# A change to a kernel

A Trainium2 kernel in Tile for eight cores. Each change is traced through the code before it is run; then its result is given, and at the end why.

## The inputs

From the reference program:

~~~python
D_MODEL = 1024
BATCH = 1
SEQ = 1024
DEPTH = 2
GRID_W = 64
CTX_LEN = 256
BLOCK = 128
RNN_WIDTH = D_MODEL
RNN_HEADS = RNN_WIDTH // 128
RNN_HEAD_DIM = RNN_WIDTH // RNN_HEADS
CONV_W = 4
CONV_LEFT = CONV_W // 2
LRU_C = 8.0
CMLP_WIDTH = D_MODEL // 2
CMLP_GROUPS = 4
CHUNK = 128
HEAD_DIM = 64
C_Q_HEADS = D_MODEL // (2 * HEAD_DIM)
C_KV_HEADS = C_Q_HEADS // 4
D_Q_HEADS = D_MODEL // (2 * HEAD_DIM)
D_KV_HEADS = D_Q_HEADS // 4
WINDOW = 128
ROPE_THETA = 10000.0
NEG_INF = -1e30
FFN_HIDDEN = -(-8 * D_MODEL // (3 * 256)) * 256
EVEN_SPLITS = (RNN_WIDTH, RNN_WIDTH, CMLP_WIDTH, CMLP_WIDTH)
EVEN_IN = sum(EVEN_SPLITS)
EVEN_MIX = RNN_WIDTH + CMLP_WIDTH
Q_SPLITS = (C_Q_HEADS * HEAD_DIM, D_Q_HEADS * HEAD_DIM)
KV_SPLITS = (C_KV_HEADS * HEAD_DIM, C_KV_HEADS * HEAD_DIM, D_KV_HEADS * HEAD_DIM, D_KV_HEADS * HEAD_DIM)
Q_COLS = sum(Q_SPLITS)
ODD_SPLITS = Q_SPLITS + KV_SPLITS
ODD_IN = sum(ODD_SPLITS)
ODD_MIX = Q_COLS
~~~

The reference program's inputs, by name, type and shape, before any split over the cores:

~~~text
x: bfloat16 [1, 1024, 1024]
c: bfloat16 [1, 1024]
ctx: bfloat16 [1, 256, 1024]
c_ctx: bfloat16 [1024]
ada_w: bfloat16 [2, 1024, 6144]
ada_b: bfloat16 [2, 6144]
ln1_g: bfloat16 [2, 1024]
ln1_b: bfloat16 [2, 1024]
ln2_g: bfloat16 [2, 1024]
ln2_b: bfloat16 [2, 1024]
ffn_w_in: bfloat16 [2, 1024, 5632]
ffn_w_out: bfloat16 [2, 2816, 1024]
ev_w_in: bfloat16 [1, 1024, 3072]
ev_w_out: bfloat16 [1, 1536, 1024]
rg_conv_w: bfloat16 [1, 4, 1024]
rg_conv_b: bfloat16 [1, 1024]
rg_gate_w: bfloat16 [1, 2, 2, 8, 128, 128]
rg_gate_b: bfloat16 [1, 2, 2, 1024]
rg_lambda: bfloat16 [1, 2, 1024]
cm_w_s: bfloat16 [1, 4, 128, 128]
cm_b_s: bfloat16 [1, 4, 128]
od_w_in: bfloat16 [1, 1024, 1536]
od_w_out: bfloat16 [1, 1024, 1024]
qn_g: bfloat16 [1, 64]
kn_g: bfloat16 [1, 64]
sink: bfloat16 [1, 8]
~~~

## The kernel

This version passes the check below. Parts that the changes do not touch are left out, as marked.

~~~python
import numpy as np
import ml_dtypes
import concourse.bass as bass
import concourse.tile as tile
from concourse import mybir
F32 = mybir.dt.float32
BF = mybir.dt.bfloat16
ACT = mybir.ActivationFunctionType
ALU = mybir.AluOpType
AX = mybir.AxisListType
GROUPS = [list(range(8))]
ALL = ("core_a", "core_b", "hbm")
ALPHA = float((2.0 * 2) ** 0.25)
EPS = 1e-6
NEG = -1e30
NF = 22
def input_shard_spec():
    return {
        "rg_conv_w": (None, None, ALL),
        "rg_conv_b": (None, ALL),
        "rg_gate_w": (None, None, None, ALL, None, None),
        "rg_gate_b": (None, None, None, ALL),
        "rg_lambda": (None, None, ALL),
    }
def _rope_tables():
    nf = 16
    row = np.repeat(np.arange(16, dtype=np.float32), 64)
    col = np.tile(np.arange(64, dtype=np.float32), 16)
    inv = (10000.0 ** (-np.arange(nf, dtype=np.float32) / nf)).astype(np.float32)
    ang = np.stack([row[:, None] * inv, col[:, None] * inv], axis=1).astype(np.float32)
    c, s = np.cos(ang), np.sin(ang)
    ct = np.stack([c, c], axis=2).reshape(1024, 64)
    st = np.stack([-s, s], axis=2).reshape(1024, 64)
    return np.concatenate([ct, st], axis=1).astype(np.float32)
def kernel(tc, ins, outs):
    nc = tc.nc
    PE, DVE, AC, PO, SP = nc.tensor, nc.vector, nc.scalar, nc.gpsimd, nc.sync
    pid = nc.partition_id()
    out = outs[0]
    rope_d = nc.inline_tensor(_rope_tables(), name="rope_tab")
    ident_d = nc.inline_tensor(np.eye(128).astype(ml_dtypes.bfloat16), name="ident_tab")
    identf_d = nc.inline_tensor(np.eye(16).astype(np.float32), name="identf_tab")
    q_i = np.arange(128)[:, None]
    k_i = np.arange(128)[None, :]
    mk = np.zeros((8, 128, 3, 128), np.float32)
    for c in range(8):
        mk[c, :, 0, :] = np.where(k_i >= q_i, 0.0, NEG) if c > 0 else NEG
        mk[c, :, 2, :] = np.where(k_i <= q_i, 0.0, NEG) if c < 7 else NEG
    mask_d = nc.inline_tensor(mk.astype(ml_dtypes.bfloat16), name="mask_tab")
    smat = np.where((np.arange(128)[:, None] % 32) == (np.arange(128)[None, :] % 32), 0.25, 0.0)
    smat_d = nc.inline_tensor(smat.astype(np.float32), name="smat_tab")
    x, ctx = ins["x"], ins["ctx"]
    ada_w, ada_b = ins["ada_w"], ins["ada_b"]
    evw, odw = ins["ev_w_in"], ins["od_w_in"]
    import contextlib
    stack = contextlib.ExitStack()
    with stack:
        P = stack.enter_context(tc.sbuf_pool(name="persist", bufs=1))
        W = stack.enter_context(tc.sbuf_pool(name="wts", bufs=8))
        LN = stack.enter_context(tc.sbuf_pool(name="lnr", bufs=4))
        XP = stack.enter_context(tc.sbuf_pool(name="xp", bufs=2))
        Z1 = stack.enter_context(tc.sbuf_pool(name="z1", bufs=1))
        Z = stack.enter_context(tc.sbuf_pool(name="zpool", bufs=1))
        psA = stack.enter_context(tc.psum_pool(name="psA", bufs=4))
        psY = stack.enter_context(tc.psum_pool(name="psY", bufs=2))
        psT = stack.enter_context(tc.psum_pool(name="psT", bufs=2))
        def pa(name="pa"):
            return psA.tile([128, 512], F32, name=name, tag="pa")
        def pt(dt=BF, name="pt"):
            return psT.tile([128, 1024 if dt == BF else 512], dt, name=name, tag="pt")
        def w8(shape, name):
            return W.tile(shape, BF, name=name, tag="w8")
        crow = P.tile([16, 128], BF, name="crow")
        SP.dma_start(out=crow[0:8, :], in_=ins["c"][0, :].rearrange("(k p) -> k p", p=128))
        SP.dma_start(out=crow[8:16, :], in_=ins["c_ctx"][:].rearrange("(k p) -> k p", p=128))
        ident = P.tile([128, 128], BF, name="ident")
        AC.dma_start(out=ident[:], in_=ident_d[:, :])
        identf = P.tile([16, 16], F32, name="identf")
        AC.dma_start(out=identf[:], in_=identf_d[:, :])
        ada1 = w8([128, 8, 256], "ada1")
        SP.dma_start(out=ada1[:], in_=ada_w[0, :, bass.ds(pid * 256, 256)].rearrange("(k p) c -> p k c", p=128))
        M0P = tc.sbuf_pool(name="mix0", bufs=1)
        M0 = M0P.__enter__()
        adab16 = M0.tile([2, 1536], BF, name="adab16")
        AC.dma_start(out=adab16[:, 0:256], in_=ada_b[0:1, bass.ds(pid * 256, 256)].to_broadcast([2, 256]))
        xt_c = w8([128, 2, 1024], "xt_c")
        SP.dma_start(out=xt_c[:], in_=ctx[0].rearrange("(t p) d -> p t d", p=128))
        xt_l = []
        for i in range(2):
            t = w8([128, 4, 1024], "xt_l")
            SP.dma_start(out=t[:], in_=x[0, i * 512:(i + 1) * 512, :].rearrange("(t p) d -> p t d", p=128))
            xt_l.append(t)
        wxg = w8([128, 8, 256], "wxg")
        SP.dma_start(out=wxg[:, :, 128:256], in_=evw[0, :, bass.ds(pid * 128 + 1024, 128)].rearrange("(k p) c -> p k c", p=128))
        SP.dma_start(out=wxg[:, :, 0:128], in_=evw[0, :, bass.ds(pid * 128, 128)].rearrange("(k p) c -> p k c", p=128))
        prow = P.tile([11, 128], BF, name="prow")
        AC.dma_start(out=prow[0:4, :], in_=ins["rg_conv_w"][0])
        AC.dma_start(out=prow[4:5, :], in_=ins["rg_conv_b"][:, :])
        AC.dma_start(out=prow[5:9, :], in_=ins["rg_gate_b"][0].rearrange("a b c -> (a b) c"))
        AC.dma_start(out=prow[9:11, :], in_=ins["rg_lambda"][0])
        gw = P.tile([128, 4, 128], BF, name="gw")
        AC.dma_start(out=gw[:], in_=ins["rg_gate_w"][0, :, :, 0].rearrange("a b i j -> i (a b) j"))
        lnrow = P.tile([48, 128], BF, name="lnrow")
        for n, (nm, l) in enumerate((("ln1_g", 0), ("ln1_b", 0), ("ln2_g", 0), ("ln2_b", 0), ("ln1_g", 1), ("ln1_b", 1))):
            PO.dma_start(out=lnrow[n * 8:(n + 1) * 8, :], in_=ins[nm][l].rearrange("(k p) -> k p", p=128))
        wuv = []
        for i in range(2):
            t = w8([128, 8, 512], "wuv")
            SP.dma_start(out=t[:], in_=evw[0, :, 2048 + 512 * i:2560 + 512 * i].rearrange("(k p) c -> p k c", p=128))
            wuv.append(t)
        wu, wv = wuv
        wug = w8([128, 8, 128], "wug")
        grp = pid % 4
        chk = pid // 4
        SP.dma_start(out=wug[:], in_=evw[0, :, bass.ds(grp * 128 + 2048, 128)].rearrange("(k p) c -> p k c", p=128))
        wsr = P.tile([128, 5, 128], BF, name="wsr")
        SP.dma_start(out=wsr[:, 0:4, :], in_=ins["cm_w_s"][0].rearrange("g p q -> p g q"))
        SP.dma_start(out=wsr[:, 4:5, :], in_=ins["cm_w_s"][0, bass.ds(grp, 1)].rearrange("g p q -> p g q"))
        bsr = P.tile([1, 5, 128], BF, name="bsr")
        SP.dma_start(out=bsr[0:1, 0:4, :], in_=ins["cm_b_s"][0:1])
        SP.dma_start(out=bsr[0:1, 4:5, :], in_=ins["cm_b_s"][0:1, bass.ds(grp, 1)])
        ada2 = w8([128, 8, 512], "ada2")
        SP.dma_start(out=ada2[:], in_=ada_w[0, :, bass.ds(pid * 512 + 2048, 512)].rearrange("(k p) c -> p k c", p=128))
        ada3 = []
        for i in range(2):
            t = w8([128, 8, 384], "ada3")
            SP.dma_start(out=t[:], in_=ada_w[1, :, bass.ds(pid * 768 + 384 * i, 384)].rearrange("(k p) c -> p k c", p=128))
            ada3.append(t)
        PO.dma_start(out=adab16[:, 256:768], in_=ada_b[0:1, bass.ds(pid * 512 + 2048, 512)].to_broadcast([2, 512]))
        PO.dma_start(out=adab16[:, 768:1536], in_=ada_b[1:2, bass.ds(pid * 768, 768)].to_broadcast([2, 768]))
        xo = P.tile([128, 1024], BF, name="xo")
        SP.dma_start(out=xo[:], in_=x[0, bass.ds(pid * 128, 128), :])
        co = P.tile([128, 2, 128], BF, name="co")
        for q in range(4):
            AC.dma_start(out=co[32 * q:32 * q + 32], in_=ctx[0, bass.ds(pid * 32, 32), :].rearrange("t (h q c) -> q t h c", h=2, q=4)[q])
        evo = []
        for i in range(3):
            t = w8([128, 4, 1024], "evo")
            SP.dma_start(out=t[:], in_=ins["ev_w_out"][0, i * 512:(i + 1) * 512, :].rearrange("(k p) c -> p k c", p=128))
            evo.append(t)
        smat_t = P.tile([128, 128], F32, name="smat_t")
        PO.dma_start(out=smat_t[:], in_=smat_d[:, :])
        epst = P.tile([128, 1], F32, name="epst")
        DVE.memset(epst[:], EPS)
        ones_r = P.tile([1, 128], BF, name="ones_r")
        DVE.memset(ones_r[:], 1.0)
        scrow = P.tile([16, 128], BF, name="scrow")
        AC.activation(scrow[:], crow[:], ACT.Silu)
        tps = pt()
        PE.transpose(tps[:, 0:16], scrow[:], ident[0:16, 0:16])
        sT = P.tile([128, 2, 8], BF, name="sT")
        DVE.tensor_copy(sT[:].rearrange("p a b -> p (a b)"), tps[:, 0:16])
# ... lines 153 to 155 left out
        arow1 = P.tile([2, 256], F32, name="arow1")
        DVE.tensor_tensor(arow1[:], aps[0:2, 0:256], adab16[:, 0:256], ALU.add)
        ag1 = P.tile([16, 256], F32, name="ag1")
        with tc.collective(replica_groups=GROUPS, shared_outs=[ag1[:]], sems=1) as cc:
            inc = cc.remote_dma_broadcast_einops(ag1[:], arow1[:], remote_sem=cc.sems[0], repeat="R p c -> S (R p) c")
            cc.wait_inc(cc.sems[0], inc, acquire=[ag1[:]])
        MBP = tc.sbuf_pool(name="mixb", bufs=11)
        MB = MBP.__enter__()
        xT = M0.tile([128, 8, 1280], BF, name="xT")
# ... lines 165 to 177 left out
        prm = P.tile([128, 11], F32, name="prm")
# ... lines 179 to 181 left out
        lnT = P.tile([128, 6, 8], F32, name="lnT")
        DVE.tensor_copy(lnT[:].rearrange("p a b -> p (a b)"), tps[:, 0:48])
        lam = prm[:, 9:11]
        sp1 = P.tile([128, 2], F32, name="sp1")
        AC.activation(sp1[:], lam, ACT.Abs)
        sp2 = P.tile([128, 2], F32, name="sp2")
        AC.activation(sp2[:], sp1[:], ACT.Exp, scale=-1.0)
        sp3 = P.tile([128, 2], F32, name="sp3")
        AC.activation(sp3[:], sp2[:], ACT.Ln, bias=1.0)
        sp4 = P.tile([128, 2], F32, name="sp4")
        DVE.tensor_scalar(sp4[:], lam, -1.0, 0.0, ALU.mult, ALU.max)
        kp = P.tile([128, 2], F32, name="kp")
        DVE.tensor_tensor(kp[:], sp3[:], sp4[:], ALU.add)
        DVE.tensor_scalar(kp[:], kp[:], 8.0, None, ALU.mult)
        kn = P.tile([128, 2], F32, name="kn")
        DVE.tensor_scalar(kn[:], kp[:], -1.0, None, ALU.mult)
        dg = P.tile([128, 4, 128], BF, name="dg")
        for j in range(4):
            DVE.tensor_scalar(dg[:, j, :], ident[:], prm[:, j:j + 1], None, ALU.mult)
        wsT = P.tile([128, 5, 128], BF, name="wsT")
# ... lines 202 to 208 left out
        m1 = P.tile([128, 2, 16], F32, name="m1")
        DVE.tensor_copy(m1[:].rearrange("p v (r j) -> p v r j", j=2), mps[:, 0:32].rearrange("p (j r v) -> p v r j", j=2, v=2))
        m1s = P.tile([128, 2, 8], F32, name="m1s")
# ... lines 212 to 215 left out
        aoT = M0.tile([128, 8, 128], BF, name="aoT")
        DVE.tensor_copy(aoT[:], xT[:, :, bass.ds(pid * 128 + 256, 128)])
        acT = M0.tile([128, 8, 128], BF, name="acT")
        DVE.tensor_copy(acT[:], xT[:, :, bass.ds(chk * 128, 128)])
        SEG = ((0, 256), (256, 512), (768, 512))
        xrp = MB.tile([128, 1286], BF, name="xrp", tag="b")
        for c0, c1 in ((0, 2), (258, 261), (1285, 1286)):
            DVE.memset(xrp[:, c0:c1], 0.0)
        PADO = (2, 261, 773)
# ... lines 225 to 230 left out
        xc = MB.tile([128, 1280], BF, name="xc", tag="b")
# ... lines 232 to 239 left out
        for d in range(2):
            rg = MB.tile([128, 1280], BF, name=f"rg{d}", tag="b")
            ig = MB.tile([128, 1280], BF, name=f"ig{d}", tag="b")
# ... lines 243 to 247 left out
            th = MB.tile([128, 1280], BF, name=f"th{d}", tag="b")
# ... lines 249 to 251 left out
        gg = MB.tile([128, 1280], BF, name="gg", tag="b")
# ... lines 253 to 271 left out
        uT = M0.tile([128, 512], BF, name="uT")
        AC.activation(uT[:], ups[:], ACT.Gelu_apprx_tanh)
        vg = M0.tile([128, 512], F32, name="vg")
        AC.activation(vg[:], vps[:], ACT.Gelu_apprx_tanh)
        vcg = M0.tile([128, 512], F32, name="vcg")
        AC.activation(vcg[:], vcps[:], ACT.Gelu_apprx_tanh)
        ucT = M0.tile([128, 128], BF, name="ucT")
        AC.activation(ucT[:], ucps[:, 0:128], ACT.Gelu_apprx_tanh)
        for d in range(2):
            rg, ig, th = sgs[d]
            aa = M0.tile([128, 1280], F32, name=f"aa{d}")
            AC.activation(aa[:], rg[:], ACT.Exp, scale=kn[:, d:d + 1])
            a2 = MB.tile([128, 1280], BF, name=f"a2{d}", tag="b")
# ... lines 285 to 287 left out
        def stats(dst, src_list, nm):
            st = M0.tile([128, len(src_list), 6], F32, name=nm + "s")
            for i, s_ in enumerate(src_list):
                DVE.bn_stats(st[:, i, :], s_)
            DVE.bn_aggr(dst, st[:].rearrange("p a b -> p (a b)"))
        mvv = M0.tile([128, 2, 2], F32, name="mvv")
        stats(mvv[:, 0, :], [vg[:]], "bv")
        stats(mvv[:, 1, :], [vcg[:]], "bvc")
        rsv = M0.tile([128, 2], F32, name="rsv")
        AC.activation(rsv[:], mvv[:, :, 1], ACT.Sqrt, bias=epst[:])
        DVE.reciprocal(rsv[:], rsv[:])
        for d in range(2):
# ... lines 300 to 302 left out
            h = MB.tile([128, 1280], BF, name=f"h{d}", tag="b")
# ... lines 304 to 309 left out
        vn = M0.tile([128, 512], BF, name="vn")
        DVE.tensor_scalar(vn[:], vg[:], mvv[:, 0, 0:1], rsv[:, 0:1], ALU.subtract, ALU.mult)
        vcn = M0.tile([128, 128], BF, name="vcn")
# ... lines 313 to 317 left out
        gmT = M0.tile([128, 4, 128], BF, name="gmT")
# ... lines 319 to 322 left out
        a2i = M0.tile([128, 8, 192], BF, name="a2i")
# ... lines 324 to 326 left out
        rec = MB.tile([128, 1280], BF, name="rec", tag="b")
# ... lines 328 to 330 left out
        a2o = M0.tile([128, 8, 192], BF, name="a2o")
        with tc.collective(replica_groups=GROUPS, shared_outs=[a2o[:]], sems=1) as cc:
            inc = cc.remote_dma_broadcast_einops(a2o[:], a2i[:], remote_sem=cc.sems[0], rearrange="R p S f -> S p R f")
            cc.wait_inc(cc.sems[0], inc, acquire=[a2o[:]])
        arow2 = M0.tile([2, 1280], BF, name="arow2")
        for off, n, wt in ((0, 512, ada2), (512, 384, ada3[0]), (896, 384, ada3[1])):
# ... lines 337 to 340 left out
        ag2b = M0.tile([16, 1280], BF, name="ag2b")
        with tc.collective(replica_groups=GROUPS, shared_outs=[ag2b[:]], sems=1, stream="s2") as cc:
            inc = cc.remote_dma_broadcast_einops(ag2b[:], arow2[:], remote_sem=cc.sems[0], repeat="R p c -> S (R p) c")
            cc.wait_inc(cc.sems[0], inc, acquire=[ag2b[:]])
        mps = pt(BF)
        for j in range(10):
            PE.transpose(mps[:, j * 16:(j + 1) * 16], ag2b[:, j * 128:(j + 1) * 128], ident[0:16, 0:16])
        m2 = P.tile([128, 2, 32], F32, name="m2")
        DVE.tensor_copy(m2[:].rearrange("p v (r j) -> p v r j", j=4), mps[:, 0:64].rearrange("p (j r v) -> p v r j", j=4, v=2))
        m3 = P.tile([128, 2, 48], F32, name="m3")
        DVE.tensor_copy(m3[:].rearrange("p v (r j) -> p v r j", j=6), mps[:, 64:160].rearrange("p (j r v) -> p v r j", j=6, v=2))
        AB = {}
        def make_ab(key, sh, sc, g, b):
            A = P.tile([128, 8], F32, name=f"A{key}")
            DVE.scalar_tensor_tensor(A[:], sc, 1.0, g, ALU.add, ALU.mult)
            B = P.tile([128, 8], F32, name=f"B{key}")
            DVE.scalar_tensor_tensor(B[:], sc, 1.0, b, ALU.add, ALU.mult)
            DVE.tensor_tensor(B[:], B[:], sh, ALU.add)
            AB[key] = (A, B)
# ... lines 360 to 363 left out
        def bcast_cols(name, l, m, ctxv):
# ... lines 365 to 376 left out
            if not ctxv:
                t = P.tile([128, 1024], BF, name=name)
# ... lines 379 to 386 left out
            t = P.tile([128, 2, 128], BF, name=name)
# ... lines 388 to 402 left out
        def ln_rows(nm, l):
            t = LN.tile([128, 1024], BF, name=f"{nm}_{l}", tag="lnr")
            AC.dma_start(out=t[:], in_=ins[nm][l:l + 1, :].to_broadcast([128, 1024]))
            return t
        def ln_rows_c(nm, l):
            t = P.tile([128, 2, 128], BF, name=f"{nm}c_{l}")
            for q in range(4):
                AC.dma_start(out=t[32 * q:32 * q + 32], in_=ins[nm][l].rearrange("(h q c) -> q h c", h=2, q=4)[q:q + 1].to_broadcast([32, 2, 128]))
            return t
        def z_half(z, st, hf, yps, g, hres, first):
            sl = slice(hf * 512, (hf + 1) * 512)
            t = Z.tile([128, 512], F32, name="zt", tag="zt")
            DVE.tensor_tensor(t[:], yps[:], g[:, sl], ALU.mult)
            if first:
                DVE.scalar_tensor_tensor(z[:, sl], hres[:, sl], ALPHA, t[:], ALU.mult, ALU.add)
            else:
                DVE.tensor_tensor(z[:, sl], hres[:, sl], t[:], ALU.add)
            DVE.bn_stats(st[:, hf, :], z[:, sl])
        def ln_finish(z, st, zn):
            mv = Z.tile([128, 2], F32, name="mv", tag="mv")
            DVE.bn_aggr(mv[:], st[:].rearrange("p a b -> p (a b)"))
            rs = Z.tile([128, 1], F32, name="rs", tag="rs")
            AC.activation(rs[:], mv[:, 1:2], ACT.Sqrt, bias=epst[:])
            DVE.reciprocal(rs[:], rs[:])
            for hf in range(2):
                sl = slice(hf * 512, (hf + 1) * 512)
                DVE.tensor_scalar(zn[:, sl], z[:, sl], mv[:, 0:1], rs[:], ALU.subtract, ALU.mult)
        def lat_transposed(zn, key, dstT):
            A, B = AB[key]
            ps = pt()
            for k in range(8):
                PE.transpose(ps[:, k * 128:(k + 1) * 128], zn[:, k * 128:(k + 1) * 128], ident[:])
            for k in range(8):
                if k % 2 == 0:
                    DVE.tensor_scalar(dstT[:, k, 0:128], ps[:, k * 128:(k + 1) * 128], A[:, k:k + 1], B[:, k:k + 1], ALU.mult, ALU.add)
                else:
                    AC.activation(dstT[:, k, 0:128], ps[:, k * 128:(k + 1) * 128], ACT.Identity, bias=B[:, k:k + 1], scale=A[:, k:k + 1])
        def residual(zn, gname, bname, l, hres):
            g = ln_rows(gname, l)
            b = ln_rows(bname, l)
            PO.tensor_tensor(hres[:], zn[:], g[:], ALU.mult)
            PO.tensor_tensor(hres[:], hres[:], b[:], ALU.add)
            PO.tensor_scalar(hres[:], hres[:], ALPHA, 0.0, ALU.mult, ALU.add)
        def ctx_ln(yps, g, hres, first, key, dstT, off):
            z = Z.tile([128, 256], F32, name="zc", tag="zc")
# ... lines 448 to 453 left out
            st = Z.tile([128, 6], F32, name="cst", tag="cst")
            DVE.bn_stats(st[:], z[:])
            mv = Z.tile([128, 2], F32, name="cmv", tag="cmv")
# ... lines 457 to 460 left out
            ms = Z.tile([128, 2], F32, name="cms", tag="cms")
            DVE.tensor_copy(ms[:], sp[:, 0:2])
            vr = Z.tile([128, 1], F32, name="cvr", tag="cvr")
# ... lines 464 to 467 left out
            zn = Z.tile([128, 256], BF, name="znc", tag="znc")
            DVE.tensor_scalar(zn[:], z[:], ms[:, 0:1], vr[:], ALU.subtract, ALU.mult)
            A, B = AB[key]
# ... lines 471 to 473 left out
            tmp = Z.tile([128, 8, 32], F32, name="ctmp", tag="ctmp")
# ... lines 475 to 477 left out
        gcs = M0.tile([128, 4, 32], BF, name="gcs")
        DVE.tensor_copy(gcs[:], a2o[:, bass.ds(chk * 4, 4), 160:192])
        def evo_k(k):
            return evo[k // 4][:, k % 4, :]
        x2T = XP.tile([128, 8, 160], BF, name="x2T", tag="x")
        yc = psY.tile([128, 512], F32, name="yc", tag="y")
# ... lines 484 to 490 left out
        zl = Z1.tile([128, 1024], F32, name="zl", tag="z")
        stl = P.tile([128, 2, 6], F32, name="stl")
        for hf in range(2):
            y = psY.tile([128, 512], F32, name="yl", tag="y")
# ... lines 495 to 501 left out
        zn1 = Z1.tile([128, 1024], BF, name="zn1", tag="zn")
        ln_finish(zl, stl, zn1)
        lat_transposed(zn1, "f0l", x2T)
        hres = P.tile([128, 1024], F32, name="hres")
        residual(zn1, "ln1_g", "ln1_b", 0, hres)
        hc = P.tile([128, 2, 128], F32, name="hc")
# ... lines 508 to 514 left out
        HP = stack.enter_context(tc.sbuf_pool(name="hid", bufs=1))
        SGP = stack.enter_context(tc.sbuf_pool(name="sgp", bufs=3))
        fin, fout = ins["ffn_w_in"], ins["ffn_w_out"]
        def load_ffn(l):
            wi, wo = [], []
            for i in range(11):
# ... lines 521 to 531 left out
        def ffn_in(wi, xx, n, hid):
            for i in range(11):
                gp, up = pa("gp"), pa("up")
                for ps, u in ((gp, 0), (up, 1)):
                    for fi in range(2):
                        for k in range(8):
                            c0 = u * 256 + fi * 128
                            PE.matmul(ps[:, fi * n:(fi + 1) * n], wi[i][:, k, c0:c0 + 128], xx[:, k, 0:n], start=(k == 0), stop=(k == 7))
                sg = SGP.tile([128, 320], BF, name="sg", tag="sg")
                AC.activation(sg[:, 0:2 * n], gp[:, 0:2 * n], ACT.Silu)
                DVE.tensor_tensor(hid[:, 2 * i:2 * i + 2, :].rearrange("p a b -> p (a b)"), sg[:, 0:2 * n], up[:, 0:2 * n], ALU.mult)
        def wo_f(wo, hf, f):
            return wo[hf * 3 + f // 8][:, f % 8, :]
        wi0, wo0 = load_ffn(0)
# ... lines 546 to 556 left out
        hid0 = HP.tile([128, NF, 160], BF, name="hid0", tag="hid")
        ffn_in(wi0, x2T, 160, hid0)
        x3T = XP.tile([128, 8, 160], BF, name="x3T", tag="x")
        zl2 = Z1.tile([128, 1024], F32, name="zl2", tag="z")
        stl2 = P.tile([128, 2, 6], F32, name="stl2")
        def lat_half(wo, hid, hf):
            y = psY.tile([128, 512], F32, name="yl", tag="y")
            for f in range(NF):
                PE.matmul(y[:], hid[:, f, 0:128], wo_f(wo, hf, f), start=(f == 0), stop=(f == NF - 1))
            return y
# ... lines 567 to 569 left out
        for f in range(NF):
            for hf in range(2):
                for q in range(4):
                    PE.matmul(yc[32 * q:32 * q + 32, hf * 128:(hf + 1) * 128], hid0[:, f, 128:160], wo_f(wo0, hf, f)[:, q * 128:(q + 1) * 128],
                              start=(f == 0 and hf == 0), stop=(f == NF - 1), tile_position=(0, 32 * q), skip_group_check=True)
        ctx_ln(yc, g2c0, hc, False, "m1c", x3T, 128)
        AT = stack.enter_context(tc.sbuf_pool(name="attn", bufs=1))
        KT = AT.tile([65, 4, 1280], BF, name="KT")
        kg = AT.tile([128, 64], BF, name="kg")
        AC.dma_start(out=kg[:], in_=ins["kn_g"][0:1, :].to_broadcast([128, 64]))
        qg = AT.tile([128, 64], BF, name="qg")
        AC.dma_start(out=qg[:], in_=ins["qn_g"][0:1, :].to_broadcast([128, 64]))
        rope = AT.tile([128, 2, 64], F32, name="rope")
        AC.dma_start(out=rope[:], in_=rope_d[bass.ds(pid * 128, 128), :].rearrange("p (a b) -> p a b", a=2))
        mask = AT.tile([128, 3, 128], BF, name="mask")
        AC.dma_start(out=mask[:], in_=mask_d[bass.ds(pid, 1)].rearrange("a p t k -> (a p) t k"))
        snk = AT.tile([128, 8], BF, name="snk")
        AC.dma_start(out=snk[:], in_=ins["sink"][0:1, :].to_broadcast([128, 8]))
        snkf = AT.tile([128, 8], F32, name="snkf")
        PO.tensor_copy(snkf[:], snk[:])
        def swap16(ap):
            return ap.rearrange("p (a b c) -> p a b c", a=2, b=2)[:, :, ::-1, :]
        tabs = {}
        for nm, g in (("q", qg), ("k", kg)):
            ca = AT.tile([128, 64], F32, name="ca" + nm)
            PO.tensor_tensor(ca[:], rope[:, 0, :], g[:], ALU.mult)
            sa = AT.tile([128, 64], F32, name="sa" + nm)
            gs = AT.tile([128, 64], F32, name="gs" + nm)
# ... lines 598 to 600 left out
        tabs["n"] = (rope[:, 0, :], rope[:, 1, :])
        kvc = pa("kvc")
        for k in range(8):
            for q in range(4):
                PE.matmul(kvc[32 * q:32 * q + 32, 0:128], x3T[:, k, 128:160], wkv[:, k, q * 128:(q + 1) * 128],
                          start=(k == 0), stop=(k == 7), tile_position=(0, 32 * q))
        kvcs = AT.tile([128, 128], BF, name="kvcs")
        DVE.tensor_copy(kvcs[32:128, :], kvc[32:128, 0:128]) if False else None
        AC.copy(kvcs[:], kvc[:, 0:128])
        sqc = AT.tile([32, 128], F32, name="sqc")
        AC.activation(sqc[:], kvc[0:32, 0:128], ACT.Square)
        ssc = AT.tile([32, 2], F32, name="ssc")
        DVE.tensor_reduce(ssc[:], sqc[:].rearrange("p (h d) -> p h d", h=2), AX.X, ALU.add)
        AC.activation(ssc[:], ssc[:], ACT.Sqrt, bias=epst[0:32, :], scale=1.0 / 64)
        DVE.reciprocal(ssc[:], ssc[:])
        for h in range(2):
            DVE.scalar_tensor_tensor(kvcs[0:32, h * 64:(h + 1) * 64], kvc[0:32, h * 64:(h + 1) * 64], ssc[:, h:h + 1], kg[0:32, :], ALU.mult, ALU.mult)
        kcs = AT.tile([64, 4, 32], BF, name="kcs")
        for b, p0 in enumerate((0, 64)):
            kcp = pt()
            for j in range(2):
                PE.transpose(kcp[0:64, j * 32:(j + 1) * 32], kvcs[p0:p0 + 32, j * 64:(j + 1) * 64], ident[p0:p0 + 32, p0:p0 + 32])
            DVE.tensor_copy(kcs[:, 2 * b:2 * b + 2, :].rearrange("p a b -> p (a b)"), kcp[0:64, 0:64])
        vcd = nc.dram_tensor("vcd", [32, 256], BF)
        PO.dma_start(out=vcd[:, 0:128], in_=kvcs[32:64, :])
        PO.dma_start(out=vcd[:, 128:256], in_=kvcs[96:128, :])
        vcg_d = nc.dram_tensor("vcg_d", [256, 256], BF)
        kcr = AT.tile([64, 8, 4, 32], BF, name="kcr")
        with tc.collective(replica_groups=GROUPS, shared_outs=[kcr[:], vcg_d[:, :]], sems=2) as cc:
            inc = cc.remote_dma_broadcast_einops(kcr[:], kcs[:], remote_sem=cc.sems[0], repeat="R p a c -> S p R a c")
            cc.wait_inc(cc.sems[0], inc, acquire=[kcr[:]])
            inc = cc.remote_dma_broadcast_einops(vcg_d[:, :], vcd[:, :], remote_sem=cc.sems[1], repeat="R t c -> S (R t) c")
            cc.wait_inc(cc.sems[1], inc, acquire=[vcg_d[:, :]])
        y = lat_half(wo0, hid0, 1)
        z_half(zl2, stl2, 1, y, g2l0, hres, False)
        zn2 = Z1.tile([128, 1024], BF, name="zn2", tag="zn")
        ln_finish(zl2, stl2, zn2)
        lat_transposed(zn2, "m1l", x3T)
        residual(zn2, "ln2_g", "ln2_b", 0, hres)
        PO.memset(KT[64:65], 1.0)
        for j in range(4):
            PO.tensor_copy(KT[0:64, j, 0:256].rearrange("p (r c) -> p r c", r=8), kcr[:, :, j, :])
        VC = AT.tile([128, 2, 4, 65], BF, name="VC")
        PO.memset(VC[:, :, :, 64:65], 1.0)
        for t in range(2):
            AC.dma_start(out=VC[:, t, :, 0:64], in_=vcg_d[t * 128:(t + 1) * 128, :].rearrange("p (j d) -> p j d", j=4))
        def proj(wt, nm):
            ps = pa(nm)
            for k in range(8):
                PE.matmul(ps[:], x3T[:, k, 0:128], wt[:, k, :], start=(k == 0), stop=(k == 7))
            return ps
        def rms(ps, c0, nh, nm):
            sq = AT.tile([128, nh * 64], F32, name="sq" + nm)
            AC.activation(sq[:], ps[:, c0:c0 + nh * 64], ACT.Square)
            ss = AT.tile([128, nh], F32, name="ss" + nm)
            DVE.tensor_reduce(ss[:], sq[:].rearrange("p (h d) -> p h d", h=nh), AX.X, ALU.add)
            AC.activation(ss[:], ss[:], ACT.Sqrt, bias=epst[:], scale=1.0 / 64)
            DVE.reciprocal(ss[:], ss[:])
            return ss
        def rope_apply(dst, ps, c0, nh, tab, rs, nm):
            ca, sa = tabs[tab]
            xn = AT.tile([128, nh, 64], F32, name="xn" + nm)
            src = ps[:, c0:c0 + nh * 64].rearrange("p (h d) -> p h d", h=nh)
            if rs is not None:
                DVE.tensor_tensor(xn[:], src, rs[:].unsqueeze(2).to_broadcast([128, nh, 64]), ALU.mult)
            else:
                AC.copy(xn[:], src)
            t1 = AT.tile([128, nh, 64], F32, name="t1" + nm)
            DVE.tensor_tensor(t1[:], xn[:], ca.unsqueeze(1).to_broadcast([128, nh, 64]), ALU.mult)
            t2 = AT.tile([128, nh, 64], F32, name="t2" + nm)
            v4 = lambda ap: ap.rearrange("p h (a b c) -> p (h a) b c", a=2, b=2)
            for b in range(2):
                xs = xn[:].rearrange("p h (a b c) -> p h a b c", a=2, b=2)[:, :, :, 1 - b, :]
                so = t2[:].rearrange("p h (a b c) -> p h a b c", a=2, b=2)[:, :, :, b, :]
                sv = sa.rearrange("p (a b c) -> p a b c", a=2, b=2)[:, :, b, :].unsqueeze(1).to_broadcast([128, nh, 2, 16])
                PO.tensor_tensor(so, xs, sv, ALU.mult)
            DVE.tensor_tensor(dst, t1[:], t2[:], ALU.add)
        kvp = proj(wkv, "kvp")
        krs = rms(kvp, 0, 2, "k")
        kn_ = AT.tile([128, 4, 64], BF, name="kn_")
        rope_apply(kn_[:, 0:2, :], kvp, 0, 2, "k", krs, "ck")
        rope_apply(kn_[:, 2:4, :], kvp, 256, 2, "n", None, "dk")
        vl = AT.tile([128, 4, 65], BF, name="vl")
        DVE.memset(vl[:, :, 64:65], 1.0)
        for b in range(2):
            AC.copy(vl[:, 2 * b:2 * b + 2, 0:64], kvp[:, 128 + 256 * b:256 + 256 * b].rearrange("p (h d) -> p h d", h=2))
        kps = pt()
        for j in range(4):
            PE.transpose(kps[0:64, j * 128:(j + 1) * 128], kn_[:, j, :], ident[:])
        kls = AT.tile([64, 4, 128], BF, name="kls")
        DVE.tensor_copy(kls[:].rearrange("p a b -> p (a b)"), kps[0:64, 0:512])
        klr = AT.tile([64, 8, 4, 128], BF, name="klr")
        VL = AT.tile([128, 8, 4, 65], BF, name="VL")
        with tc.collective(replica_groups=GROUPS, shared_outs=[klr[:], VL[:]], sems=2) as cc:
            inc = cc.remote_dma_broadcast_einops(klr[:], kls[:], remote_sem=cc.sems[0], repeat="R p a c -> S p R a c")
            cc.wait_inc(cc.sems[0], inc, acquire=[klr[:]])
            inc = cc.remote_dma_broadcast_einops(VL[:], vl[:], remote_sem=cc.sems[1], repeat="R p a c -> S p R a c")
            cc.wait_inc(cc.sems[1], inc, acquire=[VL[:]])
        QT = AT.tile([65, 2, 8, 128], BF, name="QT")
        for b, (wt, tab, nm) in enumerate(((wcq, "q", "cq"), (wdq, "n", "dq"))):
            qp = proj(wt, "qp" + nm)
            rs = rms(qp, 0, 8, nm) if b == 0 else None
            qn = AT.tile([128, 8, 64], BF, name="qn" + nm)
            rope_apply(qn[:], qp, 0, 8, tab, rs, nm)
            qps = pt()
            for h in range(8):
                PE.transpose(qps[0:64, h * 128:(h + 1) * 128], qn[:, h, :], ident[:])
            AC.mul(QT[0:64, b].rearrange("p a b -> p (a b)"), qps[0:64, :], 0.125)
        KW = AT.tile([65, 2, 3, 128], BF, name="KW")
        VW = AT.tile([128, 3, 2, 65], BF, name="VW")
        PO.memset(KW[64:65], 1.0)
        slots = ((pid * 7) // 8, pid, 7 - ((7 - pid) * 7) // 8)
        for t, sl in enumerate(slots):
            DVE.tensor_copy(KW[0:64, :, t, :], klr[:, bass.ds(sl, 1), 2:4, :].rearrange("p o j c -> p (o j) c"))
            DVE.tensor_copy(VW[:, t, :, :], VL[:, bass.ds(sl, 1), 2:4, :].rearrange("p o j c -> p (o j) c"))
        for j in range(2):
            DVE.tensor_copy(KT[0:64, j, 256:1280].rearrange("p (r c) -> p r c", r=8), klr[:, :, j, :])
        mx = AT.tile([128, 2, 8, 3], F32, name="mx")
        nm_ = AT.tile([128, 2, 8], BF, name="nm_")
        for h in range(8):
            kv = h // 4
            ps = pa("smw")
            PE.matmul(ps[:, 0:384], QT[0:64, 1, h, :], KW[0:64, kv, :, :], start=True, stop=False)
            PE.matmul(ps[:, 0:384], ident[:], mask[:], start=False, stop=True)
            DVE.reduce_max(mx[:, 1, h, 0:1], ps[:, 0:384], AX.X)
            ps = pa("smc")
            PE.matmul(ps[:, 0:256], QT[0:64, 1, h, :], KT[0:64, 2 + kv, 0:256], start=True, stop=True)
            DVE.reduce_max(mx[:, 1, h, 1:2], ps[:, 0:256], AX.X)
        DVE.tensor_copy(mx[:, 1, :, 2], snkf[:])
        for h in range(8):
            kv = h // 4
            for t, (o, n) in enumerate(SEG):
                ps = pa("smg")
                PE.matmul(ps[:, 0:n], QT[0:64, 0, h, :], KT[0:64, kv, o:o + n], start=True, stop=True)
                DVE.reduce_max(mx[:, 0, h, t:t + 1], ps[:, 0:n], AX.X)
        O = AT.tile([128, 2, 8, 64], BF, name="O")
        esk = AT.tile([128, 8], F32, name="esk")
        PT = stack.enter_context(tc.sbuf_pool(name="ptp", bufs=6))
        for b in (1, 0):
            DVE.reduce_max(nm_[:, b, :], mx[:, b], AX.X, negate=True)
            if b == 1:
                DVE.tensor_tensor(esk[:], snkf[:], nm_[:, 1, :], ALU.add)
                AC.activation(esk[:], esk[:], ACT.Exp)
            for kv in range(2):
                rp = pa("rp")
                for h in range(4):
                    PE.matmul(rp[64:65, h * 128:(h + 1) * 128], nm_[:, b, 4 * kv + h:4 * kv + h + 1], ident[:], start=True, stop=True, tile_position=(0, 64))
                AC.copy(QT[64:65, b, 4 * kv:4 * kv + 4, :].rearrange("p a b -> p (a b)"), rp[64:65, :])
            for kv in range(2):
                oacc = psY.tile([128, 512], F32, name="oacc", tag="y")
                qrhs = QT[:, b, 4 * kv:4 * kv + 4, :].rearrange("p a b -> p (a b)")
                tiles = [(KT[:, 2 * b + kv, t * 128:(t + 1) * 128], VC[:, t, 2 * b + kv, :], None) for t in range(2)]
                if b == 0:
                    tiles += [(KT[:, kv, 256 + r * 128:256 + (r + 1) * 128], VL[:, r, kv, :], None) for r in range(8)]
                else:
                    tiles += [(KW[:, kv, t, :], VW[:, t, kv, :], {0: 0, 2: 2}.get(t)) for t in range(3)]
                for i, (kt, vt, mi) in enumerate(tiles):
                    sp = pa("sT")
                    PE.matmul(sp[:], kt, qrhs, start=True, stop=(mi is None))
                    if mi is not None:
                        PE.matmul(sp[:].rearrange("p (h q) -> p h q", h=4), mask[:, mi, :], ident[:].unsqueeze(1).to_broadcast([128, 4, 128]), start=False, stop=True)
                    pT = PT.tile([128, 512], BF, name="pT", tag="pT")
                    AC.activation(pT[:], sp[:], ACT.Exp)
                    for h in range(4):
                        PE.matmul(oacc[:, h * 65:(h + 1) * 65], pT[:, h * 128:(h + 1) * 128], vt, start=(i == 0 and h == 0), stop=(i == len(tiles) - 1), skip_group_check=True)
                ov = oacc[:, 0:260].rearrange("p (h d) -> p h d", h=4)
                den = AT.tile([128, 4], F32, name=f"den{b}{kv}")
                if b == 1:
                    DVE.tensor_tensor(den[:], ov[:, :, 64], esk[:, 4 * kv:4 * kv + 4], ALU.add)
                    DVE.reciprocal(den[:], den[:])
                else:
                    DVE.reciprocal(den[:], ov[:, :, 64])
                DVE.tensor_tensor(O[:, b, 4 * kv:4 * kv + 4, :], ov[:, :, 0:64], den[:].unsqueeze(2).to_broadcast([128, 4, 64]), ALU.mult)
        OT = AT.tile([128, 8, 128], BF, name="OT")
        ops = pt()
        of = O[:].rearrange("p b h d -> p (b h d)")
        for k in range(8):
            PE.transpose(ops[:, k * 128:(k + 1) * 128], of[:, k * 128:(k + 1) * 128], ident[:])
        DVE.tensor_copy(OT[:, 0:4, :].rearrange("p a b -> p (a b)"), ops[:, 0:512])
        AC.copy(OT[:, 4:8, :].rearrange("p a b -> p (a b)"), ops[:, 512:1024])
        wi1, wo1 = load_ffn(1)
        x4T = XP.tile([128, 8, 128], BF, name="x4T", tag="x")
        zl3 = Z1.tile([128, 1024], F32, name="zl3", tag="z")
        stl3 = P.tile([128, 2, 6], F32, name="stl3")
        for hf in range(2):
            y = psY.tile([128, 512], F32, name="yl", tag="y")
            for k in range(8):
                PE.matmul(y[:], OT[:, k, :], odo[k // 4][:, k % 4, hf * 512:(hf + 1) * 512], start=(k == 0), stop=(k == 7))
            z_half(zl3, stl3, hf, y, g1l1, hres, False)
        zn3 = Z1.tile([128, 1024], BF, name="zn3", tag="zn")
        ln_finish(zl3, stl3, zn3)
        lat_transposed(zn3, "f1l", x4T)
        residual(zn3, "ln1_g", "ln1_b", 1, hres)
        lg, lb = ln_rows("ln2_g", 1), ln_rows("ln2_b", 1)
        hid1 = HP.tile([128, NF, 128], BF, name="hid1", tag="hid")
        ffn_in(wi1, x4T, 128, hid1)
        zl4 = Z1.tile([128, 1024], F32, name="zl4", tag="z")
        stl4 = P.tile([128, 2, 6], F32, name="stl4")
        for hf in range(2):
            y = lat_half(wo1, hid1, hf)
            z_half(zl4, stl4, hf, y, g2l1, hres, False)
        zf = zl4
        ln_finish(zl4, stl4, zf)
        ob = Z1.tile([128, 1024], BF, name="ob", tag="zn")
        for hf in range(2):
            sl = slice(hf * 512, (hf + 1) * 512)
            DVE.tensor_tensor(zf[:, sl], zf[:, sl], lg[:, sl], ALU.mult)
            DVE.tensor_tensor(ob[:, sl], zf[:, sl], lb[:, sl], ALU.add)
        obd = nc.dram_tensor("obd", [1024, 1024], BF)
        with tc.collective(replica_groups=GROUPS, shared_outs=[obd[:, :]], sems=1) as cc:
            inc = cc.remote_dma_broadcast_einops(obd[:, :], ob[:], remote_sem=cc.sems[0], repeat="R p c -> S (R p) c")
            cc.wait_inc(cc.sems[0], inc, acquire=[obd[:, :]])
        SP.dma_start(out=out[0], in_=obd[:, :])
~~~

## The check

Each version is built for the chip and then run in the instruction-level simulator with its race detector on. The run must end, and the outputs must be finite and agree with the reference within bounds. A version can fail by a data race, a semaphore race, a deadlock, NaN or inf, wrong values, a read of memory that it has not written, or a refusal by the build. The simulator fills memory that was never written with NaN and refuses most reads of bytes that still belong to an earlier tile. Tile gives a tile its slot at its first write; tiles of one tag take their slots in the order in which the code first writes them, while other ready work may be reordered; a deadlock over slots is found when the kernel is built.

## Change 1, to the kernel above

~~~diff
--- before.py
+++ after.py
@@ -3,6 +3,7 @@
 import concourse.bass as bass
 import concourse.tile as tile
 from concourse import mybir
+from concourse.libnrt import PhysicalAddress, get_dma_mask_from_physical, logical_to_physical_core_id
 F32 = mybir.dt.float32
 BF = mybir.dt.bfloat16
 ACT = mybir.ActivationFunctionType
@@ -717,52 +718,63 @@
             DVE.tensor_copy(KT[0:64, j, 256:1280].rearrange("p (r c) -> p r c", r=8), klr[:, :, j, :])
         mx = AT.tile([128, 2, 8, 3], F32, name="mx")
         nm_ = AT.tile([128, 2, 8], BF, name="nm_")
-        for h in range(8):
-            kv = h // 4
-            ps = pa("smw")
-            PE.matmul(ps[:, 0:384], QT[0:64, 1, h, :], KW[0:64, kv, :, :], start=True, stop=False)
-            PE.matmul(ps[:, 0:384], ident[:], mask[:], start=False, stop=True)
-            DVE.reduce_max(mx[:, 1, h, 0:1], ps[:, 0:384], AX.X)
-            ps = pa("smc")
-            PE.matmul(ps[:, 0:256], QT[0:64, 1, h, :], KT[0:64, 2 + kv, 0:256], start=True, stop=True)
-            DVE.reduce_max(mx[:, 1, h, 1:2], ps[:, 0:256], AX.X)
         DVE.tensor_copy(mx[:, 1, :, 2], snkf[:])
-        for h in range(8):
-            kv = h // 4
-            for t, (o, n) in enumerate(SEG):
-                ps = pa("smg")
-                PE.matmul(ps[:, 0:n], QT[0:64, 0, h, :], KT[0:64, kv, o:o + n], start=True, stop=True)
-                DVE.reduce_max(mx[:, 0, h, t:t + 1], ps[:, 0:n], AX.X)
         O = AT.tile([128, 2, 8, 64], BF, name="O")
         esk = AT.tile([128, 8], F32, name="esk")
         PT = stack.enter_context(tc.sbuf_pool(name="ptp", bufs=6))
-        for b in (1, 0):
-            DVE.reduce_max(nm_[:, b, :], mx[:, b], AX.X, negate=True)
-            if b == 1:
-                DVE.tensor_tensor(esk[:], snkf[:], nm_[:, 1, :], ALU.add)
-                AC.activation(esk[:], esk[:], ACT.Exp)
-            for kv in range(2):
-                rp = pa("rp")
+        def max_steps(b, kv):
+            steps = []
+            for h in range(4 * kv, 4 * kv + 4):
+                if b == 1:
+                    def win(h=h):
+                        ps = pa("smw")
+                        PE.matmul(ps[:, 0:384], QT[0:64, 1, h, :], KW[0:64, kv, :, :], start=True, stop=False)
+                        PE.matmul(ps[:, 0:384], ident[:], mask[:], start=False, stop=True)
+                        DVE.reduce_max(mx[:, 1, h, 0:1], ps[:, 0:384], AX.X)
+                    def cx(h=h):
+                        ps = pa("smc")
+                        PE.matmul(ps[:, 0:256], QT[0:64, 1, h, :], KT[0:64, 2 + kv, 0:256], start=True, stop=True)
+                        DVE.reduce_max(mx[:, 1, h, 1:2], ps[:, 0:256], AX.X)
+                    steps += [win, cx]
+                else:
+                    for t, (o, n) in enumerate(SEG):
+                        def gl(h=h, t=t, o=o, n=n):
+                            ps = pa("smg")
+                            PE.matmul(ps[:, 0:n], QT[0:64, 0, h, :], KT[0:64, kv, o:o + n], start=True, stop=True)
+                            DVE.reduce_max(mx[:, 0, h, t:t + 1], ps[:, 0:n], AX.X)
+                        steps.append(gl)
+            def fin():
+                hsl = slice(4 * kv, 4 * kv + 4)
+                DVE.reduce_max(nm_[:, b, hsl], mx[:, b, hsl], AX.X, negate=True)
+                if b == 1:
+                    DVE.tensor_tensor(esk[:, hsl], snkf[:, hsl], nm_[:, 1, hsl], ALU.add)
+                    AC.activation(esk[:, hsl], esk[:, hsl], ACT.Exp)
+                rp = pt(F32, "rp")
                 for h in range(4):
                     PE.matmul(rp[64:65, h * 128:(h + 1) * 128], nm_[:, b, 4 * kv + h:4 * kv + h + 1], ident[:], start=True, stop=True, tile_position=(0, 64))
-                AC.copy(QT[64:65, b, 4 * kv:4 * kv + 4, :].rearrange("p a b -> p (a b)"), rp[64:65, :])
-            for kv in range(2):
-                oacc = psY.tile([128, 512], F32, name="oacc", tag="y")
-                qrhs = QT[:, b, 4 * kv:4 * kv + 4, :].rearrange("p a b -> p (a b)")
-                tiles = [(KT[:, 2 * b + kv, t * 128:(t + 1) * 128], VC[:, t, 2 * b + kv, :], None) for t in range(2)]
-                if b == 0:
-                    tiles += [(KT[:, kv, 256 + r * 128:256 + (r + 1) * 128], VL[:, r, kv, :], None) for r in range(8)]
-                else:
-                    tiles += [(KW[:, kv, t, :], VW[:, t, kv, :], {0: 0, 2: 2}.get(t)) for t in range(3)]
-                for i, (kt, vt, mi) in enumerate(tiles):
-                    sp = pa("sT")
-                    PE.matmul(sp[:], kt, qrhs, start=True, stop=(mi is None))
-                    if mi is not None:
-                        PE.matmul(sp[:].rearrange("p (h q) -> p h q", h=4), mask[:, mi, :], ident[:].unsqueeze(1).to_broadcast([128, 4, 128]), start=False, stop=True)
-                    pT = PT.tile([128, 512], BF, name="pT", tag="pT")
-                    AC.activation(pT[:], sp[:], ACT.Exp)
-                    for h in range(4):
-                        PE.matmul(oacc[:, h * 65:(h + 1) * 65], pT[:, h * 128:(h + 1) * 128], vt, start=(i == 0 and h == 0), stop=(i == len(tiles) - 1), skip_group_check=True)
+                DVE.tensor_copy(QT[64:65, b, hsl, :].rearrange("p a b -> p (a b)"), rp[64:65, :])
+            return steps, fin
+        def soft_steps(b, kv):
+            oacc = psY.tile([128, 512], F32, name="oacc", tag="y")
+            qrhs = QT[:, b, 4 * kv:4 * kv + 4, :].rearrange("p a b -> p (a b)")
+            tiles = [(KT[:, 2 * b + kv, t * 128:(t + 1) * 128], VC[:, t, 2 * b + kv, :], None) for t in range(2)]
+            if b == 0:
+                tiles += [(KT[:, kv, 256 + r * 128:256 + (r + 1) * 128], VL[:, r, kv, :], None) for r in range(8)]
+            else:
+                tiles += [(KW[:, kv, t, :], VW[:, t, kv, :], {0: 0, 2: 2}.get(t)) for t in range(3)]
+            pTs = {}
+            def score(i):
+                kt, vt, mi = tiles[i]
+                sp = pt(F32, "sT")
+                PE.matmul(sp[:], kt, qrhs, start=True, stop=(mi is None))
+                if mi is not None:
+                    PE.matmul(sp[:].rearrange("p (h q) -> p h q", h=4), mask[:, mi, :], ident[:].unsqueeze(1).to_broadcast([128, 4, 128]), start=False, stop=True)
+                pTs[i] = PT.tile([128, 512], BF, name="pT", tag="pT")
+                AC.activation(pTs[i][:], sp[:], ACT.Exp)
+            def av(i):
+                for h in range(4):
+                    PE.matmul(oacc[:, h * 65:(h + 1) * 65], pTs[i][:, h * 128:(h + 1) * 128], tiles[i][1], start=(i == 0 and h == 0), stop=(i == len(tiles) - 1), skip_group_check=True)
+            def fin():
                 ov = oacc[:, 0:260].rearrange("p (h d) -> p h d", h=4)
                 den = AT.tile([128, 4], F32, name=f"den{b}{kv}")
                 if b == 1:
@@ -771,6 +783,32 @@
                 else:
                     DVE.reciprocal(den[:], ov[:, :, 64])
                 DVE.tensor_tensor(O[:, b, 4 * kv:4 * kv + 4, :], ov[:, :, 0:64], den[:].unsqueeze(2).to_broadcast([128, 4, 64]), ALU.mult)
+            n = len(tiles)
+            steps = [lambda: score(0)]
+            for i in range(1, n):
+                steps.append(lambda i=i: (score(i), av(i - 1)))
+            steps.append(lambda: (av(n - 1), fin()))
+            return steps
+        order = [(0, 0), (0, 1), (1, 0), (1, 1)]
+        msteps, mfin = max_steps(*order[0])
+        for st in msteps:
+            st()
+        mfin()
+        for gi, g in enumerate(order):
+            ss = soft_steps(*g)
+            ms, mf = max_steps(*order[gi + 1]) if gi + 1 < 4 else ([], None)
+            total = len(ss)
+            done = 0
+            for i, st in enumerate(ss):
+                while done < len(ms) and done * total <= i * len(ms):
+                    ms[done]()
+                    done += 1
+                st()
+            while done < len(ms):
+                ms[done]()
+                done += 1
+            if mf:
+                mf()
         OT = AT.tile([128, 8, 128], BF, name="OT")
         ops = pt()
         of = O[:].rearrange("p b h d -> p (b h d)")
@@ -799,15 +837,30 @@
         for hf in range(2):
             y = lat_half(wo1, hid1, hf)
             z_half(zl4, stl4, hf, y, g2l1, hres, False)
-        zf = zl4
-        ln_finish(zl4, stl4, zf)
-        ob = Z1.tile([128, 1024], BF, name="ob", tag="zn")
+        evs = [w8([128, 8, 512], "ev") for _ in range(2)]
+        mv4 = Z.tile([128, 2], F32, name="mv4", tag="mv")
+        DVE.bn_aggr(mv4[:], stl4[:].rearrange("p a b -> p (a b)"))
+        rs4 = Z.tile([128, 1], F32, name="rs4", tag="rs")
+        AC.activation(rs4[:], mv4[:, 1:2], ACT.Sqrt, bias=epst[:])
+        DVE.reciprocal(rs4[:], rs4[:])
+        obs = []
         for hf in range(2):
             sl = slice(hf * 512, (hf + 1) * 512)
-            DVE.tensor_tensor(zf[:, sl], zf[:, sl], lg[:, sl], ALU.mult)
-            DVE.tensor_tensor(ob[:, sl], zf[:, sl], lb[:, sl], ALU.add)
-        obd = nc.dram_tensor("obd", [1024, 1024], BF)
-        with tc.collective(replica_groups=GROUPS, shared_outs=[obd[:, :]], sems=1) as cc:
-            inc = cc.remote_dma_broadcast_einops(obd[:, :], ob[:], remote_sem=cc.sems[0], repeat="R p c -> S (R p) c")
-            cc.wait_inc(cc.sems[0], inc, acquire=[obd[:, :]])
-        SP.dma_start(out=out[0], in_=obd[:, :])
+            ob = Z1.tile([128, 512], BF, name=f"ob{hf}")
+            zf = Z.tile([128, 512], F32, name="zf", tag="zt")
+            DVE.scalar_tensor_tensor(zf[:], zl4[:, sl], mv4[:, 0:1], lg[:, sl], ALU.subtract, ALU.mult)
+            DVE.scalar_tensor_tensor(ob[:], zf[:], rs4[:], lb[:, sl], ALU.mult, ALU.add)
+            obs.append(ob)
+        with tc.collective(replica_groups=GROUPS, shared_outs=[e[:] for e in evs], sems=2) as cc:
+            for arm in tc.SwitchCoreId([mybir.EngineType.Pool, mybir.EngineType.SP]):
+                me = arm.logical % 8
+                dst = PhysicalAddress.from_phys(logical_to_physical_core_id(arm.logical - me, arm.node_id_4, trn_type="TRN2"), node_id=arm.node_id_4)
+                mask = get_dma_mask_from_physical(int(arm) % 128, logical_to_physical_core_id(arm.logical - me, arm.node_id_4, trn_type="TRN2"))
+                for hf in range(2):
+                    cc.remote_dma(evs[hf][:, me, :], obs[hf][:], remote_sem=cc.sems[hf], pid=dst.pnc, routing_id=dst.rid, dma_engine_mask=mask)
+                if me == 0:
+                    peers = [get_dma_mask_from_physical(logical_to_physical_core_id(arm.logical + r, arm.node_id_4, trn_type="TRN2"), int(arm) % 128) for r in range(8)]
+                    for hf in range(2):
+                        cc.wait_inc(cc.sems[hf], sum(bin(m).count("1") for m in peers), acquire=[evs[hf][:]])
+                    for hf in range(2):
+                        SP.dma_start(out=out[0, :, hf * 512:(hf + 1) * 512].rearrange("(r p) c -> p r c", p=128), in_=evs[hf][:])
~~~

### Trace

1. Hunks in order.
 - Import: three names from `concourse.libnrt`.
 - Attention: the max loops become `max_steps(b, kv)` (PSUM tag "pa", 4 slots). `rp` and the scores `sT` move to tag "pt" (2 slots), and `oacc` stays on "y" (2 slots). The row copy into `QT[64:65]` moves from AC to DVE. `pT` keeps 6 slots.
 - Driver: groups run in the order (0,0), (0,1), (1,0), (1,1), with the next group's max steps interleaved.
 - Tail: `evs` are two "w8" tiles. `mv4`, `rs4` and `zf` use Z's tags "mv", "rs" and "zt". `ob0` and `ob1` are new in Z1. The broadcast to `obd` becomes `cc.remote_dma` into one core per group of eight, with two semaphores, and that core alone stores `out`.

2. Are all maxima written before they are read? For b=0, head h gets `mx[:, 0, h, t:t + 1]` for t = 0, 1, 2 over SEG widths 256, 512, 512, which cover 1280. For b=1, `win` writes index 0, `cx` writes index 1 and `DVE.tensor_copy(mx[:, 1, :, 2], snkf[:])` writes index 2, now before any step. `fin` reads `mx[:, b, hsl]` as [128,4,3] and reduces to [128,4]. Each kv half covers its own four heads, so no entry is read unwritten.

3. Do late-bound closures pick the wrong index? `win`, `cx` and `gl` bind h (and t, o, n) by default arguments; b and kv are function arguments. The step lambda binds `i=i`. Inside `soft_steps`, `n` is 10 or 5 and is not altered afterwards. The tail rebinds `mask` to an integer, and `win` and `score` read `mask` at call time, but every step has been called by the end of the driver loop. The tile is still bound at every use.

4. Driver counts. For (0,0): 10 tiles give 1 + 9 + 1 = 11 steps; the next group has 12 max steps. At i=0, `0 <= 0` runs ms[0], and 11 <= 0 stops. At i=5 the bound is 60, so done reaches 6. At i=10 the bound is 120; done 10 gives 110, so done becomes 11. The trailing `while` runs the twelfth, then `mf()`. For (0,1), 8 steps of (1,0) spread over 11; for (1,0), 5 tiles give 6 steps with 8 max steps. For (1,1), `([], None)` is empty. `mf()` always precedes the next group's `soft_steps`, so `QT[64:65, b, hsl]` is written before its scores read it.

5. Could the two "pt" slots jam? First-write order is rp(0,0), sT0, sT1, and so on. sT2 takes sT0's slot, which is freed by `AC.activation(pTs[i][:], sp[:], ACT.Exp)`. That needs a pT slot: when pT6 is wanted, pT0 must have been read by `av(0)`, which comes in step 1. `av(0)` needs only oacc and pT0. The next rp needs its maxima, which sit in "pa" banks that DVE empties independently. No waiting edge points forward in the code.

6. oacc on "y": the third group takes the first group's bank after its `fin` reads it, earlier in the code. Does interleaving disturb accumulation? The start matmul clears only the bank it lands in, as the Trainium skill's PSUM page says; scores and maxima are in other banks. The h=1..3 columns (65..259) find clear bits at i=0 and overwrite, then add. Four heads take 260 of 512 columns. The start flag at (i=0, h=0) is issued before them, and the same page has matmuls completing in program order.

7. Operands. `rp[64:65]` with `tile_position=(0, 64)` starts at partition 64, and `DVE.tensor_copy(QT[64:65, ...], rp[64:65, :])` has one PSUM input and an SBUF output on the same partition. pt(F32) is 512 × 4 = 2048 bytes, one bank, like the BF form's 1024 × 2. `esk[:, hsl]` is made by DVE, then AC, before group (1, kv) reads it in `fin`.

8. Final normalization: `(zl4 - mean) * lg`, then `* rs4 + lb`, which equals the removed sequence. `mv4[:, 0:1]` and `rs4[:]` are F32 [128,1] scalars. All operands start at partition 0. `zf` reuses the "zt" slot: hf=1 waits for the ob0 operation to read hf=0, which comes before it.

9. Do ob0 and ob1 share one slot? If the default tag were the variable name `ob`, ob1 would wait for ob0's reader, the collective, which needs ob1 too. Test it on `rope_apply`: with tag `xn`, "xncq" would wait for "xnck", whose reader needs tabs "k"; ca "k" would wait for ca "q", which is released only after the xncq product. That loop would have stopped the passing version, so explicit names keep tiles apart. ob0 and ob1 have separate slots.

10. Space: Z1 grows by 2 × 1024 = 2048 bytes, since tag "zn" remains for zn1..zn3. In the late phase the printed pools come to about 200,000 of about 212,800 bytes per partition. In the early phase, with mix0 and mixb alive beside the persistent pools, the printed tiles come to about 207,500 including the growth. Tiles in the omitted lines of mix0 and persist are not countable, so an exact total cannot be formed. This stays a real but unproved risk of a refusal.

11. `evs`: [128,8,512] BF is 8192 bytes, equal to the w8 slot of `evo` ([128,4,1024]). Ring tiles come before them in code order. `load_ffn` is partly left out; its printed uses are wi in `ffn_in` and wo through `wo_f`, both before the tail. So slots free without needing the collective. May a sender write core 0's ev slot while wo1 is still being read there? The tiles are declared in `shared_outs`, which is where the collective announces readiness; no printed line bypasses it.

12. Semaphore counts. Core me sends hf to `evs[hf][:, me, :]` with `remote_sem=cc.sems[hf]`, using the mask of (own, core 0). Core 0 waits for `sum(bin(m).count("1") for m in peers)` with the mask of (peer r, own) for r = 0..7, the same argument order, its own send included. Each semaphore gets eight sends, one per core, and the wait is for the full total, so no subset meets it. The halves have separate semaphores. Other cores call no `wait_inc` in their arms and receive no data.

13. Layout: `evs[hf][p, r, c]` goes to out row r·128 + p and column hf·512 + c. Core r's rows are `pid * 128` from xo, so the placement is right provided arm.logical % 8 equals the partition id. `acquire=[evs[hf][:]]` precedes the SP store that reads it, and the store is 128 partitions to DRAM. The eight slices of each ev are disjoint and together fill it.

14. Only me == 0 writes `out`; previously every core stored all of it. Would seven unwritten outputs fail? The printed lines do not say which core's output is compared. The change deliberately makes the first core the gatherer, which fits one collected output but does not prove it. Crossing remote writes with transposes, a hang that the Trainium skill's debugging page describes, needs DMA transposes; only PE transposes appear in the printed lines.

15. Weighing. The attention rewrite closes at every buffer and bank. The riskiest new access is the remote write into `evs` on core 0, closed by `shared_outs`, the matched popcount sum and `acquire`. Remaining doubts are the unwritten outputs on seven cores, the 2 KiB growth and the hand-written arms. No certain fault follows, so a pass is forecast.

Verdict before the run: it passes the check (chance of passing: 70 in 100).

### Result

The version passed the check.

## Why change 1 passed

A near version read memory that it had not written, or went out of bounds:

~~~text
concourse.bass_interp.WorkerFailure: Worker process crashed during simulation: 2 (exit code 1), 4 (exit code 1), 5 (exit code 1), 6 (exit code 1), 7 (exit code 1), 8 (exit code 1)
Worker 2 raised RuntimeError: Attempt to read data for sbuf tensor ev_2984 (id: 304) accessed memory that's potentially conflicting with
- wi1_2437 (line 73, id: 268)
(The other workers' errors are in this exception's `raised`, and on stderr.)
~~~

From that version to this one:

~~~diff
--- before.py
+++ after.py
@@ -853,5 +853,5 @@
             obs.append(ob)
         with tc.collective(replica_groups=GROUPS, shared_outs=[e[:] for e in evs], sems=2) as cc:
-            for arm in tc.SwitchCoreId([mybir.EngineType.Pool]):
+            for arm in tc.SwitchCoreId([mybir.EngineType.Pool, mybir.EngineType.SP]):
                 me = arm.logical % 8
                 dst = PhysicalAddress.from_phys(logical_to_physical_core_id(arm.logical - me, arm.node_id_4, trn_type="TRN2"), node_id=arm.node_id_4)
@@ -863,4 +863,4 @@
                     for hf in range(2):
                         cc.wait_inc(cc.sems[hf], sum(bin(m).count("1") for m in peers), acquire=[evs[hf][:]])
-        for hf in range(2):
-            SP.dma_start(out=out[0, :, hf * 512:(hf + 1) * 512].rearrange("(r p) c -> p r c", p=128), in_=evs[hf][:])
+                    for hf in range(2):
+                        SP.dma_start(out=out[0, :, hf * 512:(hf + 1) * 512].rearrange("(r p) c -> p r c", p=128), in_=evs[hf][:])
~~~

The easiest place to break is the read of `evs` by `SP.dma_start(out=out[0, ...], in_=evs[hf][:])`. Every core sends its two halves to the core with `me == 0` of its group, so on the other seven `evs` gets its "w8" slot but no data. This version reads it only under `if me == 0:`, after `cc.wait_inc(... acquire=[evs[hf][:]])`. That call only declares the coming count; a dependent inside the arm waits for that arm's count. Eight sends fill the eight slices `evs[hf][:, me, :]`, and the wait sums the eight peers' mask bits, so the store sees the whole tile.

The near version put the store after the switch, so every core ran it. On a core other than the receiver the slot still held an FFN weight tile: the message names `ev_2984` and `wi1_2437`. It lists workers 2 and 4 to 8; likely, counting from 1, the receiver is worker 1, which is absent, and worker 3 is merely unreported. Waiting cannot repair that, because no bytes ever arrive there. Adding `mybir.EngineType.SP` to the switch goes with the SP store now issued inside the arm. The deciding rule, that a read of a slot's earlier bytes is refused, comes from the check and the message.

On a chip. No chip run of this version is shown, and a pass in the simulator leaves that open.

The trace in hindsight. The forecast was right. Steps 12 and 13 decided it: eight sends, a full count, a store after `acquire`. Step 14 saw that only `me == 0` writes `out`, but missed why the store must sit there: the other seven cores hold an `evs` that nobody wrote. The result settles step 14's doubt over seven unwritten outputs and step 10's over 2048 bytes more in Z1. Step 10's totals leaned on left-out lines, step 11's claim about `load_ffn` and readiness partly on a guess.

To carry over. When an all-to-all push becomes a gather into one core, check that every read of the gathered buffer sits in the arm of the core that receives it, since on the other cores its slot still holds an earlier tile.
